# A change to a kernel

A Trainium2 kernel in raw Bass. Each change is traced through the code before it is run; then its result is given, and at the end why.

## The inputs

From the reference program:

~~~python
D_MODEL = 1024
BATCH = 1
SEQ = 512
DEPTH = 2
DEC_BATCH = 8
DEC_SEQ = 8
PAST_LEN = 2048
PAGE_SIZE = 128
HEAD_DIM = 64
A_HEADS = 8
A_KV_HEADS = 2
IDX_HEADS = 8
IDX_DIM = 64
TOPK_MAX = 256
B_HEADS = 8
C_HEADS = 8
C_KV_HEADS = 4
D_FF = 4 * D_MODEL
ROPE_THETA = 10000.0
NORM_EPS = 1e-6
SUBLN_EPS = 1e-5
Q_BLOCK = 128
A_Q_W = A_HEADS * HEAD_DIM
A_KV_W = A_KV_HEADS * HEAD_DIM
IDX_Q_W = IDX_HEADS * IDX_DIM
B_W = B_HEADS * HEAD_DIM
AB_SECTIONS = (A_Q_W, A_KV_W, A_KV_W, IDX_Q_W, IDX_DIM, IDX_HEADS, B_W, B_W, B_W)
AB_IN_W = A_Q_W + 2 * A_KV_W + IDX_Q_W + IDX_DIM + IDX_HEADS + 3 * B_W
AB_OUT_W = A_Q_W + B_W
C_Q_W = C_HEADS * 2 * HEAD_DIM
C_KV_W = C_KV_HEADS * 2 * HEAD_DIM
C_IN_W = C_Q_W + 2 * C_KV_W
kernel_name = 'hybrid_dsa_stickbreak_diffattn_step'
~~~

The reference program's inputs, by name, type and shape:

~~~text
x_prompt: float32 [1, 512, 1024]
x_sample: float32 [8, 8, 1024]
cache_a_k: float32 [1, 160, 128, 2, 64]
cache_a_v: float32 [1, 160, 128, 2, 64]
cache_a_kidx: float32 [1, 160, 128, 64]
cache_b_k: float32 [1, 160, 128, 8, 64]
cache_b_v: float32 [1, 160, 128, 8, 64]
cache_c_k: float32 [1, 160, 128, 4, 128]
cache_c_v: float32 [1, 160, 128, 4, 128]
page_table: int32 [8, 16]
norm_mix_pre: float32 [2, 1024]
norm_mix_post: float32 [2, 1024]
norm_ffn_pre: float32 [2, 1024]
norm_ffn_post: float32 [2, 1024]
w_in_ab: float32 [1, 1024, 2888]
w_out_ab: float32 [1, 1024, 1024]
w_in_c: float32 [1, 1024, 2048]
w_out_c: float32 [1, 1024, 1024]
c_lambda_q1: float32 [1, 64]
c_lambda_k1: float32 [1, 64]
c_lambda_q2: float32 [1, 64]
c_lambda_k2: float32 [1, 64]
c_subln: float32 [1, 128]
w_up: float32 [2, 1024, 4096]
w_down: float32 [2, 4096, 1024]
~~~

## The kernel

This version passes the check below. Parts that the changes do not touch are left out, as marked.

~~~python
import math
from contextlib import ExitStack
import concourse.bass as bass
import numpy as np
from concourse import mybir
F32 = mybir.dt.float32
I32 = mybir.dt.int32
ALU = mybir.AluOpType
ACT = mybir.ActivationFunctionType
AX = mybir.AxisListType
ds = bass.ds
P = 128
D = 1024
KD = D // P
SEQ = 512
NB, NQ = 8, 8
NS = NB * NQ
T = SEQ + NS
TH = T // 2
PAGES = 16
GP = 4
HD = 64
SCALE = HD ** -0.5
BIG = 1.0e30
EPS, SUB_EPS = 1e-6, 1e-5
LAMBDA_INIT = 0.8 - 0.6 * math.exp(-0.3 * 1)
KEYS = PAGES * P
KN = KEYS + NS
KPAD = KEYS + P
TOP_PROMPT, TOP_SAMPLE = 128, 256
HALF = KEYS // 2
IW = HALF + NS
OFF = [0, 128, 384, 768]
PW = 1280
N_AB, N_C, N_UP, N_OUT = 18, 12, 32, 8
RING = 4
G_AB = 0
# ... lines 38 to 45 left out
O_AB = 0
# ... lines 47 to 51 left out
O_UP1 = O_OUT1 + N_OUT
O_DN1 = O_UP1 + N_UP
# ... lines 54 to 60 stand in the diff
for _n, _w in CONST:
    COFF[_n] = CW
    CW += _w
def constants():
    c = np.zeros((P, CW), np.float32)
    def put(name, value):
        c[:value.shape[0], COFF[name]:COFF[name] + value.shape[1]] = value
    put("ident", np.eye(P))
    rot = np.zeros((P, P))
# ... lines 70 to 85 left out
    kb, kq = np.arange(NS)[None, :] // NQ, np.arange(NS)[None, :] % NQ
# ... lines 87 to 94 left out
    put("sel_b", ((q // 64 == j // 8) & (q % 8 == j % 8)) * 1.0)
    put("sel_c", (((q // 16) % 2 == j // 8) & (q % 8 == j % 8)) * 1.0)
# ... lines 97 to 105 stand in the diff
    put("topk_neg", np.array([[2 * IW - TOP_SAMPLE + 1] + [w - TOP_PROMPT + 1 for w in (256, 384, 512)]] * P))
    return c
def trunk(nc, x_t, weights, w_v_ab, w_v_c, gains, subln, lambdas, const, pages, kidx, kv_ab, kv_c,
          y_t, ak_t, ik_t, bk_t, v_ab, ck_t, v_c):
    with ExitStack() as ctx:
        def sb(name, width, dt=F32):
            return ctx.enter_context(nc.sbuf_tensor(name, [P, width], dt))
        def sem(name):
            return ctx.enter_context(nc.semaphore(name))
        n_phys = kidx.shape[0]
        cst = sb("cst", CW)
        C = {n: cst[:, COFF[n]:COFF[n] + w] for n, w in CONST}
# ... lines 118 to 120 left out
        hs = sb("hs", KD * T)[:].rearrange("p (c t) -> p c t", c=KD)
# ... lines 122 to 129 left out
        def area(start, width):
            return arena[:, start:start + width]
# ... lines 132 to 135 left out
        KVR = 4
        GW = GP * 640
        kv_ring = area(RNG0, KVR * GW).rearrange("p (s x) -> p s x", s=KVR)
        sqs0 = sb("sqs", 2 * T)
# ... lines 140 to 145 stand in the diff
        vt = area(vt0, 5 * VW).rearrange("p (t w) -> p t w", t=5)
        per0 = vt0 + 5 * VW
        pen_s = area(per0, IW)
        pen_p = area(per0 + IW, PW)
        tr0 = per0 + IW + PW
        wv = area(RNG0, KD * VW).rearrange("p (k w) -> p k w", k=KD)
# ... lines 152 to 155 left out
        wvc = area(RNG0, KD * 512).rearrange("p (k w) -> p k w", k=KD)
        ps = [ctx.enter_context(nc.psum_tensor(f"ps{i}", [P, 1024], F32)) for i in range(4)]
        loads = sem("loads")
        wv_landed = sem("wv_landed")
        w_landed = [sem(f"w_landed{i}") for i in range(RING)]
        w_used = sem("w_used")
        dense_out = sem("dense_out")
        rot_done, rope_done = sem("rot_done"), sem("rope_done")
        sq_ready, sq_used = sem("sq_ready"), sem("sq_used")
        rstd_ready = sem("rstd_ready")
        relu_sq = sem("relu_sq")
        vtok_ready, vtok_out = sem("vtok_ready"), sem("vtok_out")
        ready0 = sem("ready0")
        kidx_landed = sem("kidx_landed")
        kv_landed = [sem(f"kv_landed{i}") for i in range(KVR)]
        kv_free = sem("kv_free")
        stored = sem("stored")
# ... lines 173 to 179 stand in the diff
        i_staged, i_qk, i_relu, i_add = sem("i_staged"), sem("i_qk"), sem("i_relu"), sem("i_add")
        PH = {"I": {n: sem(f"pI_{n}") for n in ("staged", "qk", "read", "soft")}}
        for kind in "ABC":
            PH[kind] = {n: sem(f"p{kind}_{n}") for n in
                        ("staged", "q_staged", "qk", "read", "max", "exp", "expo", "soft", "turned", "turn_out", "pv", "out")}
        SM = {}
        for kind in ("ab", "c"):
            SM[kind] = {n: sem(f"s{kind}_{n}") for n in
                        ("staged", "qk", "out_a", "out_b", "max", "prob", "sp1", "sp2", "sp3", "prob_b", "turned",
                         "turn_a", "turn_b", "pv", "weighed", "picked", "done")}
        def prompt_buffers(start, turned):
            o = {}
            at = start
            for name, w in (("q", 1024), ("k", 2048), ("s", 2048), ("e", 2048)):
                o[name] = area(at, w).rearrange("p (r x) -> p r x", r=2)
                at += w
            o["pt"] = area(turned, 2048).rearrange("p (r x) -> p r x", r=2)
            o["v"] = sqs0[:, 0:1024].rearrange("p (r x) -> p r x", r=2)
# ... lines 198 to 204 stand in the diff
        LAST_READ = {"A": "read", "B": "expo", "C": "exp"}
        EARLY = "AC"
# ... lines 207 to 215 left out
        def unit_of(kind, it, t, back):
# ... lines 217 to 219 left out
            r, i = UNITS_OF[kind][u % n]
            return body, r, i, u % n, it * n + (u + 1)
        s_a = area(tr0, KPAD)
# ... lines 223 to 236 stand in the diff
        sub_r = area(trc, 2 * T).rearrange("p (s t) -> p s t", s=2)
        om_c = area(trc + 4 * KPAD, 1024).rearrange("p (e x) -> p e x", e=2)
        assert trc + 4 * KPAD + 1024 + 1280 <= RNG0
        kx = [area(tr0, 4096), area(RNG0 + KD * VW, 4096)]
        assert RNG0 + KD * VW + 4096 <= arena.shape[-1]
        ti = tr0 + 4096
        relu_s = area(ti, 2 * IW).rearrange("p (s x) -> p s x", s=2)
# ... lines 244 to 258 stand in the diff
        def _(sp):
            sp.dma_start(cst[:], const).then_inc(loads, 16)
# ... lines 261 to 265 left out
            sp.dma_start(wv, w_v_ab).then_inc(wv_landed, 16)
# ... lines 267 to 296 left out
        def _(pool):
            def stream(g0, g1):
                def block(g, slot):
                    if not isinstance(g, int) or g >= RING:
                        pool.wait_ge(w_used, g - (RING - 1))
                    src = weights[g] if isinstance(g, int) else weights[ds(g, 1)].rearrange("o p x -> (o p) x")
                    pool.dma_start(wring[:, slot], src.rearrange("p (k m) -> p k m", k=KD)).then_inc(w_landed[slot], 16)
# ... lines 304 to 306 left out
                rounds = (g1 - start) // RING
# ... lines 308 to 311 left out
                    block(g, g % RING)
            def stage(kind, bufs):
# ... lines 314 to 320 stand in the diff
                        v0, k_in = ds(v0, P), src[:, ds(kc, 1), 0:SEQ].rearrange("p o t -> p (o t)")
                    pool.tensor_copy(bufs["v"][:, r].rearrange("p (t x) -> p t x", t=4), vw[:, 0:4, v0])
# ... lines 323 to 326 left out
                    pool.sem_inc(ph["staged"], 1)
                for r in range(2):
                    chunk(0, r)
                with pool.Fori(1, BODIES[kind]) as it:
                    for r in range(2):
                        pool.wait_ge(ph["pv"], it * 8 + (4 * r - 4))
                        pool.sem_inc(slot_free, 1)
# ... lines 334 to 338 left out
                    pool.memset(bufs["k"][0:64, r, 512:1024], 0.0)
                    pool.drain()
# ... lines 341 to 354 stand in the diff
        def halves(t):
            return t[:].rearrange("p (h x) -> p h x", h=2)[:, :, 0:TH]
        def two(ap):
            return ap.rearrange("p (h x) -> p h x", h=2)
        @block.tensor
        def _(pe):
# ... lines 361 to 383 left out
            def dense(g0, o0, n_out, inp, sub=1, peel=0, after=None):
                per = 4 if sub == 1 else 2
                rounds = (n_out - peel) // per
                left = n_out - peel - rounds * per
                def straight(j0, j1):
                    for j in range(j0, j1):
                        output(g0 + j * sub, o0 + j, g0 + j * sub, o0 + j, inp, sub, True)
# ... lines 391 to 396 stand in the diff
                        if after:
                            after(i * per + j, j, False)
                straight(n_out - left, n_out)
            def rotate(o0, r0, src):
                def rot(j, jstat, static):
                    if static and jstat == 0:
                        return
                    pe.wait_ge(dense_out, j + o0)
                    if not static or r0 + jstat >= 2:
                        pe.wait_ge(rope_done, j + (r0 - 1))
                    for h in range(2):
                        mm = pe.matmul(ps[2][:, h * 512:h * 512 + TH], C["rot"],
                                       src[:, jstat - 1, h * TH:(h + 1) * TH] if static
                                       else src[:, ds(j - 1, 1), h * TH:(h + 1) * TH].rearrange("p o t -> p (o t)"),
                                       start=True, stop=True)
                    mm.then_inc(rot_done, 1)
                return rot
            def token_major(v0, w, width, landed_n):
                pe.wait_ge(wv_landed, landed_n)
                for t in range(5):
                    m = P if t < 4 else NS
                    if t >= 2:
                        pe.wait_ge(vtok_out, v0 + t - 1)
                    out = ps[2 + t % 2]
                    for k in range(KD):
                        mm = pe.matmul(out[0:m, 0:512], hs[:, k, t * P:t * P + m], w[:, k, 0:512],
                                       start=(k == 0), stop=(k == KD - 1))
                    if width > 512:
                        for k in range(KD):
                            mm = pe.matmul(out[0:m, 512:width], hs[:, k, t * P:t * P + m], w[:, k, 512:width],
                                           start=(k == 0), stop=(k == KD - 1))
                    mm.then_inc(vtok_ready, 1)
# ... lines 429 to 441 left out
            def prompt(kind, bufs, v_static=None, before=None):
# ... lines 443 to 478 left out
                                mm = pe.transpose(to, p_tile, C["ident"])
# ... lines 480 to 482 left out
                def sums(it, t, exists, back):
# ... lines 484 to 489 left out
                    at = (u % 2) * 512
# ... lines 491 to 507 left out
                pipeline(pe, kind, 2 if kind in EARLY else 3, step)
# ... lines 509 to 527 stand in the diff
                    mm = pe.matmul(t[:, lo:lo + w], C["zeros"], cst[:, 0:w], start=first, stop=not first)
                return mm
            clear(True)
            pe.wait_ge(kidx_landed, 16 * NB * PAGES)
            with pe.Fori(0, NB // 2) as p:
                for s in range(2):
                    pe.wait_ge(i_staged, p * 2 + (s + 1))
                    if s == 1:
# ... lines 536 to 561 stand in the diff
                sm = SM["ab"]
                pe.wait_ge(sm["staged"], p + 1)
                for e in range(2):
                    for g in range(5):
# ... lines 566 to 571 left out
                        if g < 4:
                            pe.wait_ge(kv_landed[g], p * 256 + 64 * (e + 1))
                            slot = kv_ring[:, g].rearrange("p (n x) -> p n x", n=GP)
# ... lines 575 to 581 stand in the diff
                                      start=(c == 0), stop=(c == 3))
                        mm = pe.matmul(ps[0][64 * e:64 * e + 64, lo:lo + w], qz_a[:, e], ka, start=True, stop=False)
                        if g < 4:
                            mm.then_inc(kv_free, 1)
                        pe.matmul(ps[0][64 * e:64 * e + 64, lo:lo + w], sel_e[:, e, min(g // 2, 1)], pen, start=False,
                                  stop=True).then_inc(sm["qk"], 1)
                for m in range(10):
# ... lines 589 to 598 left out
                    src = s_a if m < 5 else z_b
# ... lines 600 to 629 left out
            def block_tail(layer, ni, g_out, o_out, g_up, o_up, g_dn, o_dn):
# ... lines 631 to 633 left out
                pe.wait_ge(h_ready, KD * (2 * layer + 2))
# ... lines 635 to 640 left out
            pe.wait_ge(h_ready, KD * 3)
# ... lines 642 to 649 stand in the diff
            def sample_c(p):
                sm = SM["c"]
                pe.wait_ge(sm["staged"], p + 1)
                for e in range(2):
                    for g in range(5):
# ... lines 655 to 659 left out
                        if g < 4:
                            pe.wait_ge(kv_landed[g], p * 256 + (1024 + 64 * (e + 1)))
                            slot = kv_ring[:, g, 0:GP * 512].rearrange("p (n x) -> p n x", n=GP)
                            kc = [slot[:, :, P * c:P * (c + 1)] for c in range(4)]
                        else:
                            kc = [qc[:, 8 + c, SEQ:T] for c in range(4)]
# ... lines 666 to 715 left out
        def _(act):
            def norm(ni, src):
# ... lines 718 to 722 left out
                for k in range(KD):
                    if 8 * ni + k >= 2:
                        act.wait_ge(sq_used, 8 * ni + k - 1)
                    act.activation(sqs[:, k % 2], src[:, k], ACT.Square).then_inc(sq_ready, 1)
                act.wait_ge(sq_used, 8 * ni + 8)
# ... lines 728 to 743 stand in the diff
                ph, units, n = PH["I"], UNITS_OF["I"], len(UNITS_OF["I"])
                with act.Fori(0, BODIES["I"]) as it:
                    for t in range(n):
                        w = (units[t][1] + 1) * P
                        act.wait_ge(ph["qk"], it * n + (t + 1))
# ... lines 749 to 752 left out
                        act.activation(z, psv, ACT.Relu, scale=SCALE).then_inc(ph["read"], 1)
            def prompt(kind, bufs):
                ph = PH[kind]
                streams = 1 if kind == "C" else 2
# ... lines 757 to 763 stand in the diff
                def turned_out(it, t, exists):
                    if not exists(2):
                        return
                    _, r, i, u, count = unit_of(kind, it, t, 2)
                    w = (i + 1) * P
                    act.wait_ge(ph["turned"], count)
                    if exists(4):
                        act.wait_ge(ph["pv"], count - 2)
                    if streams == 2:
                        act.activation(both(bufs["pt"][:, u % 2], w), both(ps[2][:], w), ACT.Copy).then_inc(ph["turn_out"], 1)
                    else:
                        act.activation(bufs["pt"][:, u % 2, 0:w], ps[2][:, 0:w], ACT.Copy).then_inc(ph["turn_out"], 1)
# ... lines 776 to 778 left out
                def step(it, t, exists):
# ... lines 780 to 801 left out
                    if kind == "B" and exists(1):
                        _, r, i, u, count = unit_of(kind, it, t, 1)
                        act.wait_ge(ph["expo"], count)
# ... lines 805 to 815 left out
            act.wait_ge(ready0, 1)
# ... lines 817 to 831 stand in the diff
                    act.wait_ge(i_add, p * 2 + (s + 1))
# ... lines 833 to 838 stand in the diff
                sm = SM["ab"]
                act.wait_ge(sm["staged"], p + 1)
                for m in range(10):
# ... lines 842 to 844 left out
                    act.wait_ge(sm["qk"], p * 10 + (m + 1))
                    act.activation(z_b[64 * e:64 * e + 64, g * 512:g * 512 + w], ps[1][64 * e:64 * e + 64, lo:lo + w],
                                   ACT.Copy, scale=SCALE).then_inc(sm["out_b"], 1)
                act.wait_ge(sm["max"], p + 1)
                act.activation(s_a[:, 0:KN], s_a[:, 0:KN], ACT.Exp, bias=small[:, 16:17],
                               accum_out=small[:, 18:19]).then_inc(sm["prob"], 1)
# ... lines 851 to 863 left out
            def tail(g_out, o_out, ni, g_up, o_up, g_dn, o_dn):
# ... lines 865 to 867 left out
                if ni == 1:
                    act.wait_ge(stored, 80)
                else:
                    act.wait_ge(stored, 128)
# ... lines 872 to 874 left out
            tail(G_OUT0, O_OUT0, 1, G_UP0, O_UP0, G_DN0, O_DN0)
# ... lines 876 to 882 stand in the diff
            prompt("C", PB1)
            with act.Fori(0, NB // 2) as p:
                sm = SM["c"]
                act.wait_ge(sm["staged"], p + 1)
                for m in range(10):
# ... lines 888 to 890 left out
                    act.wait_ge(sm["qk"], p * 10 + (m + 1))
                    act.activation(s_c[:, e, g * 512:g * 512 + w], ps[0][:, lo:lo + w], ACT.Copy,
                                   scale=SCALE).then_inc(sm["out_a"], 1)
                    if m == 9 or m == 6:
                        e = 0 if m == 6 else 1
                        act.wait_ge(sm["max"], p * 2 + (e + 1))
                        act.activation(s_c[:, e, 0:KN], s_c[:, e, 0:KN], ACT.Exp, bias=small[:, 16 + e:17 + e],
                                       accum_out=small[:, 18 + e:19 + e]).then_inc(sm["prob"], 1)
# ... lines 899 to 912 left out
        def _(dve):
# ... lines 914 to 925 left out
            def rotate(n, n0, r0, dst):
                with dve.Fori(0, n) as j:
                    dve.wait_ge(rot_done, j + (r0 + 1))
                    x = dst[:, ds(j + n0, 1)].rearrange("p o t -> p (o t)")
                    dve.tensor_tensor(two(rope_t), halves(ps[2]), two(C["sin"]), ALU.mult)
                    dve.tensor_tensor(x, x, C["cos"], ALU.mult)
                    dve.drain()
                    dve.tensor_tensor(x, x, rope_t, ALU.add).then_inc(rope_done, 1)
                    dve.drain()
            def token_major(v0, dst, width):
                for t in range(5):
                    m = P if t < 4 else NS
                    dve.wait_ge(vtok_ready, v0 + t + 1)
                    dve.tensor_copy(dst[0:m, t, 0:width], ps[2 + t % 2][0:m, 0:width]).then_inc(vtok_out, 1)
            def square(layer, n0):
                with dve.Fori(0, N_UP) as j:
                    dve.wait_ge(dense_out, j + (n0 + 1))
                    u = U[:, ds(j, 1)].rearrange("p o t -> p (o t)")
                    dve.tensor_tensor(u, u, u, ALU.mult).then_inc(relu_sq, 1)
            def prompt_indexer(bufs):
                ph, units, n = PH["I"], UNITS_OF["I"], len(UNITS_OF["I"])
# ... lines 947 to 957 stand in the diff
                        r, i = units[t]
                        w = (i + 1) * P
                        dve.wait_ge(ph["read"], it * n + (t + 1))
# ... lines 961 to 1022 left out
                                op = dve.tensor_scalar(diag[:, s * P:(s + 1) * P], C["ident"], st[:, 4 + s:5 + s], None, ALU.mult)
                        else:
                            dve.scalar_tensor_tensor(st[:, 6:7], st[:, 5:6], small[:, 3:4], st[:, 2:3], ALU.mult, ALU.mult)
                            op = dve.tensor_scalar(diag[:, 0:P], C["ident"], st[:, 4:5], None, ALU.mult)
# ... lines 1027 to 1062 left out
            dve.sem_inc(lam_sum, 1)
# ... lines 1064 to 1067 left out
            dve.tensor_scalar(lam, lam, LAMBDA_INIT, None, ALU.add)
            dve.drain()
# ... lines 1070 to 1089 stand in the diff
                for s in range(2):
                    b = p * 2 + s
                    dve.wait_ge(i_add, b + 1)
# ... lines 1093 to 1099 stand in the diff
                    dve.tensor_copy(wz[64:128, s, ds(b * 16 + 8, 8)], w2[64:128, ds(b * 8, 8)])
                    dve.drain()
                    dve.sem_inc(i_staged, 1)
            dve.wait_ge(i_add, NB + 3)
# ... lines 1104 to 1123 stand in the diff
            dve.memset(thr_i, 0)
            dve.memset(cand_i, 1 << 30)
            dve.memset(bit_i, 1 << 30)
            dve.drain()
            dve.tensor_scalar(sgn, keep_f, 2.0, -1.0, ALU.mult, ALU.add)
# ... lines 1129 to 1175 stand in the diff
            dve.memset(qz0[:, 0:1024], 0.0)
            dve.memset(s_a[:, KN:KPAD], 0.0)
# ... lines 1178 to 1180 left out
            with dve.Fori(0, NB // 2) as p:
                for e in range(2):
# ... lines 1183 to 1191 stand in the diff
                            dve.tensor_copy(sel_e[:, e, h, x * 8:(x + 1) * 8], C["ident"][:, at])
                dve.drain()
                dve.sem_inc(sm["staged"], 1)
                for m in range(10):
# ... lines 1196 to 1198 left out
                    dve.wait_ge(sm["qk"], p * 10 + (m + 1))
                    dve.tensor_scalar(s_a[64 * e:64 * e + 64, g * 512:g * 512 + w], ps[0][64 * e:64 * e + 64, lo:lo + w],
                                      SCALE, None, ALU.mult).then_inc(sm["out_a"], 1)
# ... lines 1202 to 1204 left out
                for e in range(2):
                    rows = slice(64 * e, 64 * e + 64)
# ... lines 1207 to 1291 left out
            for k in range(KD):
                dve.wait_ge(sub_rstd, k + 1)
                dve.scalar_tensor_tensor(hs[:, k], hs[:, k], small[:, 9:10], sub_r[:, k % 2], ALU.mult, ALU.mult).then_inc(sub_done, 1)
            tail(1, 5, O_UP1)
def kernel(x_prompt, x_sample, cache_a_k, cache_a_v, cache_a_kidx, cache_b_k, cache_b_v, cache_c_k, cache_c_v,
# ... lines 1297 to 1300 left out
    def flat(a, *shape):
        return np.asarray(a).reshape(shape)
# ... lines 1303 to 1309 stand in the diff
    up, down = np.asarray(w_up), np.asarray(w_down)
    def blocks(w):
# ... lines 1312 to 1349 left out
    rows = [(ak_n.T, (2, HD)), (v_n[:, :P], (2, HD)), (ik_n.T, (HD,)), (tokens(bk_n), (8, HD)), (v_n[:, P:], (8, HD)),
            (tokens(ck_n), (4, 2 * HD)), (vc_n, (4, 2 * HD))]
# ... lines 1352 to 1355 left out
~~~

## The check

Each version is built for the chip and then run in the instruction-level simulator with its race detector on. The run must end, and the outputs must be finite and agree with the reference within bounds. A version can fail by a data race, a semaphore race, a deadlock, NaN or inf, wrong values, a read of memory that it has not written, or a refusal by the build. The simulator fills memory that was never written with NaN and refuses most reads of bytes that still belong to an earlier tile. The race detector takes semaphore waits and drains, with what follows from them, as order. Queue order serves between TensorE's matmuls and transposes, except in the row-tile case below; on another engine it does not order a compute instruction's write after an earlier compute instruction's read, whatever the distance. It also counts as data races, when nothing orders them, two engines on one PSUM bank and 32-partition quadrant, reads included; two matmuls from different row tiles of one tiling mode into one bank and quadrant; and two Pool instructions in which different Q7 cores both read or both write the same 16 partitions, the cores being counted from each operand's start partition. A wait on an engine's compute instruction covers its earlier compute instructions. Most reads of SBUF or PSUM bytes last written under another tensor's name are refused, padding included.

## Change 1, to the kernel above

~~~diff
--- before.py
+++ after.py
@@ -54,7 +54,7 @@
 CONST = [("ident", 128), ("rot", 128), ("ones", 128), ("zeros", 128), ("cos", T), ("sin", T),
          ("tri", 128), ("strict", 128), ("mask_i", NS), ("mask_b", NB * NS), ("mask_c", NB * NS),
          ("expand", 128), ("qmask", NS), ("sel_a", 64), ("sel_b", 16), ("sel_c", 16),
-         ("kvmask", 2), ("bmask", 8), ("cmask", 4), ("pairs", 128), ("prefix", 128),
+         ("kvmask", 2), ("bmask", 8), ("cmask", 4),
          ("coef", 2), ("topk", 4), ("topk_neg", 4)]
 COFF = {}
 CW = 0
@@ -97,9 +97,6 @@
     put("kvmask", ((q // 32) % 2 == np.arange(2)[None, :]) * 1.0)
     put("bmask", ((q // 8) % 8 == np.arange(8)[None, :]) * 1.0)
     put("cmask", (q // 32 == np.arange(4)[None, :]) * 1.0)
-    same = (q // 16 == k // 16) & (q % 8 == k % 8)
-    put("pairs", same * 1.0)
-    put("prefix", (same & ((q // 8) % 2 == 0) & ((k // 8) % 2 == 1)) * 1.0)
     comp = (q // 8) % 2
     put("coef", np.concatenate([comp == 0, -1.0 * (comp == 1)], axis=1) * 1.0)
     put("topk", np.array([[TOP_SAMPLE] + [TOP_PROMPT] * 3] * P))
@@ -140,6 +137,8 @@
         sqs = sqs0[:].rearrange("p (s t) -> p s t", s=2)
         rstd = sb("rstd", T)
         rope_t = sqs[:, 0]
+        IQ, IK, AQ, AK, BQ, BK = 0, 4, 5, 9, 10, 14
+        N_I = IK + 1
         VW = 648
         qk = area(0, 18 * T).rearrange("p (c t) -> p c t", c=18)
         vt0 = 18 * T
@@ -173,7 +172,6 @@
         h_ready, x_ready = sem("h_ready"), sem("x_ready")
         sub_sq, sub_stat, sub_rstd, sub_done = sem("sub_sq"), sem("sub_stat"), sem("sub_rstd"), sem("sub_done")
         lam_sum, lam_exp = sem("lam_sum"), sem("lam_exp")
-        sel_cnt, sel_sum = sem("sel_cnt"), sem("sel_sum")
         sel_done = sem("sel_done")
         slot_free = sem("slot_free")
         iw_a, iw_b = sem("iw_a"), sem("iw_b")
@@ -198,7 +196,7 @@
             o["st"] = small[:, 32:48]
             assert at <= RNG0
             return o
-        PB0 = prompt_buffers(tr0, 5 * T)
+        PB0 = prompt_buffers(tr0, 0)
         PB1 = prompt_buffers(trc, trc + 7168)
         UNITS_OF = {kind: [(r, i) for r in range(2) for i in range(1 if kind == "I" else 0, 4)] for kind in "IABC"}
         BODIES = {"I": 2, "A": 2, "B": 2, "C": 4}
@@ -223,14 +221,15 @@
         z_b = area(tr0 + KPAD, KPAD)
         e_b = area(tr0 + 2 * KPAD, KPAD)
         pt_a = area(tr0 + 2 * KPAD, KPAD)
-        pt_b = area(5 * T, KPAD)
+        pt_b = area(0, KPAD)
         assert tr0 + 3 * KPAD <= RNG0
         qz0 = area(tr0 + 3 * KPAD, 1024)
         assert tr0 + 3 * KPAD + 1024 <= RNG0
         qz_a = qz0[:, 0:128].rearrange("p (e x) -> p e x", e=2)
         qz_b = qz0[:, 128:768].rearrange("p (e x) -> p e x", e=2)
         sel_e = qz0[:, 768:1024].rearrange("p (e h x) -> p e h x", e=2, h=2)
-        om = area(5 * T + KPAD, 640)
+        om = area(KPAD, 640)
+        assert KPAD + 640 <= N_I * T
         s_c = area(trc, 2 * KPAD).rearrange("p (e x) -> p e x", e=2)
         pt_c = area(trc + 2 * KPAD, 2 * KPAD).rearrange("p (e x) -> p e x", e=2)
         qz_c = area(trc + 4 * KPAD + 1024, 1280).rearrange("p (e x) -> p e x", e=2)
@@ -244,15 +243,16 @@
         qz_i = area(ti + 2 * IW, 256).rearrange("p (s x) -> p s x", s=2)
         wz = area(ti + 256 + 2 * IW, 256).rearrange("p (s x) -> p s x", s=2)
         w2 = area(ti + 512 + 2 * IW, NS)
-        wt8 = area(ti + 512 + 2 * IW + NS, NS)
+        iw_t = sqs[0:8, 1]
         assert ti + 512 + 2 * IW + 2 * NS <= RNG0
-        flip_s = area(tr0, IW)
-        flip_p = area(tr0 + IW, PW)
-        junk = area(tr0 + IW + PW, IW)
-        cum = area(tr0 + 2 * IW + PW, IW)
-        selw = area(tr0 + 3 * IW + PW, 64)
+        SEL_W = [IW] + [(i + 1) * P for i in range(1, 4)]
+        SEL_AT = [sum(SEL_W[:j]) for j in range(5)]
+        flip, junk, cum = ([area(at + SEL_AT[j], SEL_W[j]) for j in range(4)] for at in (0, tr0, tr0 + SEL_AT[4]))
+        assert SEL_AT[4] <= 4 * T
+        selw = area(tr0 + 2 * SEL_AT[4], 64)
         cnt, sgn, kk, thr_b, keep_f, above, rest = (selw[:, 4 * j:4 * j + 4] for j in range(7))
         init_s = selw[:, 40:41]
+        other = selw[:, 41:42]
         cand_i, thr_i, bit_i, keep_i = (isel[:, 4 * j:4 * j + 4] for j in range(4))
         block = ctx.enter_context(nc.Block())
         @block.sync
@@ -314,7 +314,7 @@
                 ph = PH[kind]
                 src, vw = (qc, vtc) if kind == "C" else (qk, vt)
                 def chunk(it, r):
-                    kc, v0 = (it * 2 + (14 + r), it * 256 + (r * P + P)) if kind == "B" else (it + 8, it * P)
+                    kc, v0 = (it * 2 + (BK + r), it * 256 + (r * P + P)) if kind == "B" else (it + 8, it * P)
                     if isinstance(it, int):
                         v0, k_in = slice(v0, v0 + P), src[:, kc, 0:SEQ]
                     else:
@@ -341,14 +341,15 @@
             stream(0, G_OUT0 + RING)
             pool.wait_ge(sel_done, 1)
             clear_keys(PB0, 2)
+            pool.wait_ge(rope_done, 10)
             for s in range(2):
-                pool.tensor_copy(PB0["k"][64 * s:64 * s + 64, 0, s * 512:(s + 1) * 512], qk[64 * s:64 * s + 64, 4, 0:SEQ])
+                pool.tensor_copy(PB0["k"][64 * s:64 * s + 64, 0, s * 512:(s + 1) * 512], qk[64 * s:64 * s + 64, AK, 0:SEQ])
                 pool.drain()
             pool.sem_inc(PH["A"]["staged"], 1)
             pool.wait_ge(PH["A"]["qk"], 16)
             stage("B", PB0)
             stream(G_OUT0 + RING, G_OUT1 + RING)
-            pool.wait_ge(vtok_out, 11)
+            pool.wait_ge(vtok_out, 10)
             clear_keys(PB1, 2)
             stage("C", PB1)
             stream(G_OUT1 + RING, G_ALL)
@@ -391,6 +392,9 @@
                         if after:
                             after(j, j, True)
                 straight(0, peel)
+                if rounds == 0:
+                    straight(peel, n_out)
+                    return
                 with pe.Fori(0, rounds) as i:
                     for j in range(peel, peel + per):
                         output((i, per * sub), i * per + (o0 + j), g0 + j * sub, o0 + j, inp, sub, False)
@@ -509,19 +513,22 @@
             pe.wait_ge(loads, 96)
             norm_stats(0)
             pe.wait_ge(h_ready, KD)
-            dense(G_AB, O_AB, 10, hs, peel=2, after=rotate(O_AB, 0, qk))
-            rotate(O_AB, 0, qk)(10, 10, True)
-            dense(G_AB + 10, O_AB + 10, 8, hs)
-            pe.wait_ge(rope_done, 10)
-            token_major(0, wv, VW, 16)
+            dense(G_AB, O_AB, N_I, hs, peel=N_I, after=rotate(O_AB, 0, qk))
+            rotate(O_AB, 0, qk)(N_I, N_I, True)
+            pe.wait_ge(wv_landed, 16)
+            for k in range(KD):
+                for h in range(2):
+                    mm = pe.matmul(ps[3][0:8, h * 512:h * 512 + TH], wv[:, k, 640:648], hs[:, k, h * TH:(h + 1) * TH],
+                                   start=(k == 0), stop=(k == KD - 1))
+            mm.then_inc(iw_a, 1)
+            pe.wait_ge(dense_out, N_I)
+            pe.wait_ge(iw_b, 1)
+            for t in range(4):
+                pe.transpose(ps[0][:, t * 8:(t + 1) * 8], iw_t[:, t * P:(t + 1) * P], C["ident"][0:8, 0:8])
+            pe.matmul(ps[0][:, 512:512 + NS], C["expand"][0:8, :], iw_t[:, SEQ:T], start=True, stop=True).then_inc(iw_a, 1)
+            pe.wait_ge(iw_b, 2)
+            pe.wait_ge(rope_done, N_I)
             pe.sem_inc(i_add, 2)
-            pe.wait_ge(vtok_out, 6)
-            pe.sem_inc(kv_free, 2)
-            pe.wait_ge(dense_out, N_AB)
-            pe.transpose(ps[0][0:8, 0:NS], vt[0:NS, 4, 640:648], C["ident"][0:NS, 0:NS]).then_inc(iw_a, 1)
-            pe.wait_ge(iw_b, 1)
-            pe.matmul(ps[0][:, 512:512 + NS], C["expand"][0:8, :], wt8[0:8, :], start=True, stop=True).then_inc(iw_a, 1)
-            pe.wait_ge(iw_b, 2)
             parts = [(ps[0], 0, 512), (ps[0], 512, 512), (ps[1], 0, NS)]
             def clear(first):
                 for t, lo, w in parts:
@@ -536,26 +543,26 @@
                         pe.wait_ge(i_relu, p * 2 + 1)
                     for h in range(2):
                         pe.matmul(ps[2][:, h * 512:(h + 1) * 512], qz_i[:, s], kx[s][:, ds(p * 1024 + h * 512, 512)], start=True, stop=True)
-                    pe.matmul(ps[3][:, 0:NS], qz_i[:, s], qk[:, 9, SEQ:T], start=True, stop=True).then_inc(i_qk, 1)
+                    pe.matmul(ps[3][:, 0:NS], qz_i[:, s], qk[:, IK, SEQ:T], start=True, stop=True).then_inc(i_qk, 1)
                 for s in range(2):
                     pe.wait_ge(i_relu, p * 2 + (s + 1))
                     for (t, lo, w), at in zip(parts, (0, 512, HALF)):
                         mm = pe.matmul(t[:, lo:lo + w], wz[:, s], relu_s[:, s, at:at + w], start=False, stop=False)
                     mm.then_inc(i_add, 1)
             clear(False).then_inc(i_add, 1)
-            pe.wait_ge(i_relu, NB)
-            pe.sem_inc(kv_free, KVR - 2)
             prompt_indexer(PB0)
-            for j in range(1):
-                pe.wait_ge(sel_cnt, 1)
-                pe.matmul(ps[3][:, 0:1], C["pairs"], cnt[:, 0:1], start=True, stop=True).then_inc(sel_sum, 1)
-            with pe.Fori(0, 31) as b:
-                pe.wait_ge(sel_cnt, b + 2)
-                pe.matmul(ps[3][:, 0:1], C["pairs"], cnt[:, 0:1], start=True, stop=True).then_inc(sel_sum, 1)
-            pe.wait_ge(sel_cnt, 33)
-            pe.matmul(ps[3][:, 0:1], C["pairs"], cnt[:, 0:1], start=True, stop=True).then_inc(sel_sum, 1)
-            pe.wait_ge(sel_cnt, 34)
-            pe.matmul(ps[3][:, 0:1], C["prefix"], cnt[:, 0:1], start=True, stop=True).then_inc(sel_sum, 1)
+            pe.wait_ge(PH["I"]["read"], len(UNITS_OF["I"]) * BODIES["I"])
+            dense(G_AB + N_I, O_AB + N_I, N_AB - N_I, hs, peel=1)
+            token_major(0, wv, 640, 16)
+            pe.sem_inc(kv_free, KVR)
+            pe.wait_ge(dense_out, N_AB)
+            pe.wait_ge(vtok_out, 5)
+            with pe.Fori(0, AK + 1 - AQ) as j:
+                pe.wait_ge(rope_done, j + N_I)
+                for h in range(2):
+                    mm = pe.matmul(ps[2][:, h * 512:h * 512 + TH], C["rot"],
+                                   qk[:, ds(j + AQ, 1), h * TH:(h + 1) * TH].rearrange("p o t -> p (o t)"), start=True, stop=True)
+                mm.then_inc(rot_done, 1)
             prompt("A", PB0, v_static=vt)
             prompt("B", PB0, before="A")
             def sample_ab(p):
@@ -575,7 +582,7 @@
                             ka, kb = slot[:, :, 0:P], [slot[:, :, P * (c + 1):P * (c + 2)] for c in range(4)]
                             pen = pen_s[:, (g % 2) * 512:(g % 2 + 1) * 512]
                         else:
-                            ka, kb = qk[:, 4, SEQ:T], [qk[:, 14 + c, SEQ:T] for c in range(4)]
+                            ka, kb = qk[:, AK, SEQ:T], [qk[:, BK + c, SEQ:T] for c in range(4)]
                             pen = pen_s[:, HALF:IW]
                         for c in range(4):
                             pe.matmul(ps[1][64 * e:64 * e + 64, lo:lo + w], qz_b[:, e, c * 64:(c + 1) * 64], kb[c],
@@ -642,8 +649,8 @@
             dense(G_C, O_C, N_C, hs, peel=4, after=rotate(O_C, 10, qc))
             rotate(O_C, 10, qc)(12, 12, True)
             pe.wait_ge(rope_done, 22)
-            token_major(6, wvc, 512, 32)
-            pe.wait_ge(vtok_out, 11)
+            token_major(5, wvc, 512, 32)
+            pe.wait_ge(vtok_out, 10)
             pe.sem_inc(kv_free, KVR)
             pe.wait_ge(dense_out, O_C + N_C)
             prompt("C", PB1)
@@ -728,16 +735,16 @@
                 act.activation(two(rstd[:, 0:T]), halves(ps[3]), ACT.Ln, bias=eps, scale=1.0 / D)
                 act.drain()
                 act.activation(rstd[:, 0:T], rstd[:, 0:T], ACT.Exp, scale=-0.5).then_inc(rstd_ready, 1)
-            def outputs(g0, o0, n_out, dst, func, sub=1):
+            def outputs(g0, o0, n_out, dst, func, sub=1, d0=0):
                 per = 4 if sub == 1 else 2
                 rounds = n_out // per
                 def one(g, o, j, static_j, jreg):
                     act.wait_ge(w_used, g)
-                    to = dst[:, static_j] if jreg is None else dst[:, ds(jreg, 1)].rearrange("p o t -> p (o t)")
-                    act.activation(two(to), halves(ps[j % 2]), func).then_inc(dense_out, 1)
+                    to = dst[:, d0 + static_j] if jreg is None else dst[:, ds(jreg, 1)].rearrange("p o t -> p (o t)")
+                    act.activation(two(to), halves(ps[(o0 + j) % 2]), func).then_inc(dense_out, 1)
                 with act.Fori(0, rounds) as i:
                     for j in range(per):
-                        one(i * (per * sub) + (g0 + (j + 1) * sub), None, o0 + j, j, i * per + j)
+                        one(i * (per * sub) + (g0 + (j + 1) * sub), None, o0 + j, j, i * per + (j + d0))
                 for j in range(rounds * per, n_out):
                     one(g0 + (j + 1) * sub, None, o0 + j, j, None)
             def prompt_indexer(bufs):
@@ -757,7 +764,7 @@
                 def both(t, w):
                     return t.rearrange("p (s x) -> p s x", s=2)[:, :, 0:w]
                 def stage_q(it, r):
-                    c = it * 2 + ({"A": 0, "B": 10, "C": 0}[kind] + r)
+                    c = it * 2 + ({"A": AQ, "B": BQ, "C": 0}[kind] + r)
                     src = qc if kind == "C" else qk
                     q = src[:, c, 0:SEQ] if isinstance(c, int) else src[:, ds(c, 1), 0:SEQ].rearrange("p o t -> p (o t)")
                     act.activation(bufs["q"][:, r, 0:512], q, ACT.Copy, scale=SCALE).then_inc(ph["q_staged"], 1)
@@ -817,15 +824,9 @@
             act.wait_ge(lam_sum, 1)
             act.activation(small[:, 12:14], small[:, 10:12], ACT.Exp).then_inc(lam_exp, 1)
             norm(0, xs)
-            outputs(G_AB, O_AB, N_AB, qk, ACT.Copy)
-            act.wait_ge(rope_done, 10)
-            act.wait_ge(vtok_out, 5)
-            act.drain()
-            act.dma_start(ak_t, qk[:, 4, :]).then_inc(stored, 16)
-            act.dma_start(ik_t, qk[0:64, 9, :]).then_inc(stored, 16)
-            act.dma_start(bk_t, qk[:, 14:18, :]).then_inc(stored, 16)
-            act.dma_start(v_ab[0:SEQ, :].rearrange("(t p) w -> p t w", p=P), vt[:, 0:4, 0:640]).then_inc(stored, 16)
-            act.dma_start(v_ab[SEQ:T, :], vt[0:NS, 4, 0:640]).then_inc(stored, 16)
+            outputs(G_AB, O_AB, N_I, qk, ACT.Copy)
+            act.wait_ge(iw_a, 1)
+            act.activation(two(iw_t), halves(ps[3])[0:8], ACT.Copy, scale=8 ** -0.5).then_inc(iw_b, 1)
             with act.Fori(0, NB // 2) as p:
                 for s in range(2):
                     act.wait_ge(i_qk, p * 2 + (s + 1))
@@ -833,6 +834,18 @@
                     act.activation(relu_s[:, s, 0:HALF], ps[2][:], ACT.Relu, scale=SCALE)
                     act.activation(relu_s[:, s, HALF:IW], ps[3][:, 0:NS], ACT.Relu, scale=SCALE).then_inc(i_relu, 1)
             prompt_indexer(PB0)
+            outputs(G_AB + N_I, O_AB + N_I, N_AB - N_I, qk, ACT.Copy, d0=N_I)
+            for t in range(5):
+                m = P if t < 4 else NS
+                act.wait_ge(vtok_ready, t + 1)
+                act.activation(vt[0:m, t, 0:640], ps[2 + t % 2][0:m, 0:640], ACT.Copy).then_inc(vtok_out, 1)
+            act.wait_ge(rope_done, 10)
+            act.drain()
+            act.dma_start(ak_t, qk[:, AK, :]).then_inc(stored, 16)
+            act.dma_start(ik_t, qk[0:64, IK, :]).then_inc(stored, 16)
+            act.dma_start(bk_t, qk[:, BK:BK + 4, :]).then_inc(stored, 16)
+            act.dma_start(v_ab[0:SEQ, :].rearrange("(t p) w -> p t w", p=P), vt[:, 0:4, 0:640]).then_inc(stored, 16)
+            act.dma_start(v_ab[SEQ:T, :], vt[0:NS, 4, 0:640]).then_inc(stored, 16)
             prompt("A", PB0)
             prompt("B", PB0)
             with act.Fori(0, NB // 2) as p:
@@ -876,7 +889,7 @@
             norm(4, xs)
             outputs(G_C, O_C, N_C, qc, ACT.Copy)
             act.wait_ge(rope_done, 22)
-            act.wait_ge(vtok_out, 11)
+            act.wait_ge(vtok_out, 10)
             act.dma_start(ck_t, qc[:, 8:12, :]).then_inc(stored, 16)
             act.dma_start(v_c[0:SEQ, :].rearrange("(t p) w -> p t w", p=P), vtc[:, 0:4, :]).then_inc(stored, 16)
             act.dma_start(v_c[SEQ:T, :], vtc[0:NS, 4, :]).then_inc(stored, 16)
@@ -947,11 +960,11 @@
                 dve.drain()
                 dve.memset(bufs["k"][64:128, 0, 0:512], 0.0)
                 dve.memset(bufs["k"][0:64, 0, 512:1024], 0.0)
-                dve.tensor_copy(bufs["k"][0:64, 0, 0:512], qk[0:64, 9, 0:SEQ])
-                dve.tensor_copy(bufs["k"][64:128, 0, 512:1024], qk[64:128, 9, 0:SEQ])
+                dve.tensor_copy(bufs["k"][0:64, 0, 0:512], qk[0:64, IK, 0:SEQ])
+                dve.tensor_copy(bufs["k"][64:128, 0, 512:1024], qk[64:128, IK, 0:SEQ])
                 with dve.Fori(0, BODIES["I"]) as it:
                     for r in range(2):
-                        dve.tensor_copy(bufs["q"][:, r, 0:512], qk[:, ds(it * 2 + (5 + r), 1), 0:SEQ].rearrange("p o t -> p (o t)"))
+                        dve.tensor_copy(bufs["q"][:, r, 0:512], qk[:, ds(it * 2 + (IQ + r), 1), 0:SEQ].rearrange("p o t -> p (o t)"))
                     dve.drain()
                     dve.sem_inc(ph["staged"], 1)
                     for t in range(n):
@@ -1070,20 +1083,15 @@
             dve.tensor_scalar(small[:, 3:4], lam, -1.0, None, ALU.mult)
             dve.scalar_tensor_tensor(wrow[:, 0:1], C["coef"][:, 1:2], lam, C["coef"][:, 0:1], ALU.mult, ALU.add)
             pre_norm(0)
-            rotate(10, 0, 0, qk)
+            rotate(N_I, 0, 0, qk)
             dve.memset(vt[64:128, 4, :], 0.0)
-            token_major(0, vt, VW)
-            dve.drain()
-            dve.tensor_scalar(vt[:, :, 640:648], vt[:, :, 640:648], 8 ** -0.5, None, ALU.mult)
             dve.memset(pen_p, 0.0)
             dve.memset(qz_i, 0.0)
             dve.drain()
-            dve.sem_inc(vtok_out, 1)
             for i in range(4):
                 dve.tensor_copy(pen_p[:, OFF[i] + i * P:OFF[i] + (i + 1) * P], C["tri"])
-            dve.wait_ge(iw_a, 1)
-            dve.tensor_copy(wt8[0:8, :], ps[0][0:8, 0:NS]).then_inc(iw_b, 1)
             dve.wait_ge(iw_a, 2)
+            dve.tensor_copy(vt[:, 0:4, 640:648], ps[0][:, 0:32].rearrange("p (t h) -> p t h", t=4))
             dve.tensor_tensor(w2, ps[0][:, 512:512 + NS], C["qmask"], ALU.mult).then_inc(iw_b, 1)
             dve.drain()
             with dve.Fori(0, NB // 2) as p:
@@ -1093,7 +1101,7 @@
                     for half in range(2):
                         to = qz_i[64 * half:64 * half + 64, s, 64 * half:64 * half + 64].rearrange("p (c o q) -> p c o q", c=4, o=2)
                         for o in range(2):
-                            dve.tensor_copy(to[:, :, o, :], qk[64 * o:64 * o + 64, 5:9, ds(b * NQ + SEQ, NQ)])
+                            dve.tensor_copy(to[:, :, o, :], qk[64 * o:64 * o + 64, IQ:IQ + 4, ds(b * NQ + SEQ, NQ)])
                     dve.memset(wz[:, s], 0.0)
                     dve.drain()
                     dve.tensor_copy(wz[0:64, s, ds(b * 16, 8)], w2[0:64, ds(b * 8, 8)])
@@ -1104,20 +1112,28 @@
             dve.tensor_copy(pen_s[:, 0:HALF], ps[0][:])
             dve.tensor_tensor(pen_s[:, HALF:IW], ps[1][:, 0:NS], C["mask_i"], ALU.add)
             prompt_indexer(PB0)
-            probs = [(pen_s, flip_s, 0)] + [(pen_p[:, OFF[i]:OFF[i] + (i + 1) * P], flip_p[:, OFF[i]:OFF[i] + (i + 1) * P], i)
-                                            for i in range(1, 4)]
-            def count(which, scalar, op):
-                for a, f, j in probs:
-                    x = f if which else a
-                    w = x.shape[-1]
-                    s = scalar if isinstance(scalar, float) else scalar[:, j:j + 1]
-                    dve.tensor_scalar(junk[:, 0:w], x, s, None, op, ALU.add, accum_out=cnt[:, j:j + 1])
-                    dve.drain()
-                dve.sem_inc(sel_cnt, 1)
-            dve.drain()
-            count(False, 0.0, ALU.is_ge)
-            dve.wait_ge(sel_sum, 1)
-            dve.tensor_copy(cnt[:, 0:1], ps[3][:, 0:1])
+            scores = [pen_s] + [pen_p[:, OFF[i]:OFF[i] + (i + 1) * P] for i in range(1, 4)]
+            swap = [i ^ 8 for i in range(32)]
+            def count(src, scalar, op, out=junk):
+                for j in range(4):
+                    x = scalar if isinstance(scalar, float) else scalar[:, j:j + 1]
+                    dve.tensor_scalar(out[j], src[j], x, None, op, ALU.add, accum_out=cnt[:, j:j + 1])
+                dve.drain()
+                dve.stream_shuffle(other, cnt[:, 0:1], swap)
+                dve.drain()
+            def search_round():
+                count(flip, cand_i.bitcast(F32), ALU.is_ge)
+                dve.tensor_scalar(keep_f[:, 0:1], cnt[:, 0:1], other, kk[:, 0:1], ALU.add, ALU.is_ge)
+                dve.tensor_tensor(keep_f[:, 1:4], cnt[:, 1:4], kk[:, 1:4], ALU.is_ge)
+                dve.tensor_scalar(bit_i, bit_i, 1, None, ALU.logical_shift_right)
+                dve.drain()
+                dve.copy_predicated(thr_i, keep_f.bitcast(I32), cand_i)
+                dve.drain()
+                dve.tensor_tensor(cand_i, thr_i, bit_i, ALU.bitwise_or)
+                dve.drain()
+            dve.drain()
+            count(scores, 0.0, ALU.is_ge)
+            dve.tensor_tensor(cnt[:, 0:1], cnt[:, 0:1], other, ALU.add)
             dve.drain()
             dve.tensor_tensor(keep_f, cnt, C["topk"], ALU.is_ge)
             dve.tensor_tensor(kk, C["topk"], C["topk_neg"], ALU.subtract)
@@ -1129,47 +1145,37 @@
             dve.tensor_tensor(kk, kk, keep_f, ALU.mult)
             dve.drain()
             dve.tensor_tensor(kk, kk, C["topk_neg"], ALU.add)
-            for a, f, j in probs:
-                dve.tensor_scalar(f, a, sgn[:, j:j + 1], None, ALU.mult)
-            dve.drain()
-            with dve.Fori(0, 31) as b:
-                count(True, cand_i.bitcast(F32), ALU.is_ge)
-                dve.wait_ge(sel_sum, b + 2)
-                dve.tensor_copy(cnt[:, 0:1], ps[3][:, 0:1])
-                dve.tensor_scalar(bit_i, bit_i, 1, None, ALU.logical_shift_right)
-                dve.drain()
-                dve.tensor_tensor(keep_f, cnt, kk, ALU.is_ge)
-                dve.drain()
-                dve.copy_predicated(thr_i, keep_f.bitcast(I32), cand_i)
-                dve.drain()
-                dve.tensor_tensor(cand_i, thr_i, bit_i, ALU.bitwise_or)
-                dve.drain()
+            for j in range(4):
+                dve.tensor_scalar(flip[j], scores[j], sgn[:, j:j + 1], None, ALU.mult)
+            dve.drain()
+            search_round()
+            with dve.Fori(0, 6):
+                for _ in range(5):
+                    search_round()
             dve.tensor_tensor(thr_b, thr_i.bitcast(F32), sgn, ALU.mult)
             dve.drain()
-            count(False, thr_b, ALU.is_gt)
-            dve.wait_ge(sel_sum, 33)
-            dve.tensor_copy(cnt[:, 0:1], ps[3][:, 0:1])
+            count(scores, thr_b, ALU.is_gt)
+            dve.tensor_tensor(cnt[:, 0:1], cnt[:, 0:1], other, ALU.add)
             dve.drain()
             dve.tensor_tensor(rest, C["topk"], cnt, ALU.subtract)
             dve.drain()
-            for a, f, j in probs:
-                dve.tensor_scalar(f, a, thr_b[:, j:j + 1], None, ALU.is_equal, ALU.add, accum_out=cnt[:, j:j + 1])
-            dve.drain()
-            dve.sem_inc(sel_cnt, 1)
-            dve.wait_ge(sel_sum, 34)
-            dve.tensor_copy(init_s, ps[3][:, 0:1])
-            dve.drain()
-            for a, f, j in probs:
-                w = a.shape[-1]
-                dve.tensor_tensor_scan(cum[:, 0:w], f, f, init_s if j == 0 else 0.0, ALU.add, ALU.bypass)
-                dve.drain()
-                dve.scalar_tensor_tensor(f, cum[:, 0:w], rest[:, j:j + 1], f, ALU.is_le, ALU.mult)
-                dve.drain()
-                dve.scalar_tensor_tensor(f, a, thr_b[:, j:j + 1], f, ALU.is_gt, ALU.add)
-                dve.drain()
-                dve.tensor_scalar(a, f, -1.0, BIG, ALU.add, ALU.mult)
-                dve.drain()
+            count(scores, thr_b, ALU.is_equal, out=flip)
+            dve.scalar_tensor_tensor(init_s, other, -1.0, C["coef"][:, 1:2], ALU.mult, ALU.mult)
+            dve.drain()
+            for j in range(4):
+                dve.tensor_tensor_scan(cum[j], flip[j], flip[j], init_s if j == 0 else 0.0, ALU.add, ALU.bypass)
+            dve.drain()
+            for j in range(4):
+                dve.scalar_tensor_tensor(flip[j], cum[j], rest[:, j:j + 1], flip[j], ALU.is_le, ALU.mult)
+            dve.drain()
+            for j in range(4):
+                dve.scalar_tensor_tensor(flip[j], scores[j], thr_b[:, j:j + 1], flip[j], ALU.is_gt, ALU.add)
+            dve.drain()
+            for j in range(4):
+                dve.tensor_scalar(scores[j], flip[j], -1.0, BIG, ALU.add, ALU.mult)
+            dve.drain()
             dve.sem_inc(sel_done, 1)
+            rotate(AK + 1 - AQ, AQ, N_I, qk)
             prompt("A", PB0)
             prompt("B", PB0)
             dve.wait_ge(stored, 80)
@@ -1183,9 +1189,9 @@
                     tok = ds(p * 16 + (e * NQ + SEQ), NQ)
                     for o in range(2):
                         rows = slice(64 * o, 64 * o + 64)
-                        dve.tensor_copy(qz_a[rows, e, 32 * o:32 * o + 32].rearrange("p (c q) -> p c q", c=4), qk[rows, 0:4, tok])
+                        dve.tensor_copy(qz_a[rows, e, 32 * o:32 * o + 32].rearrange("p (c q) -> p c q", c=4), qk[rows, AQ:AQ + 4, tok])
                         dve.tensor_copy(qz_b[rows, e, 0:320].rearrange("p (c x) -> p c x", c=4)[:, :, 8 * o:8 * o + 8],
-                                        qk[rows, 10:14, tok])
+                                        qk[rows, BQ:BQ + 4, tok])
                     for h in range(2):
                         at = ds(p * 32 + (e * 16 + h * 8), 8)
                         for x in range(8):
@@ -1303,7 +1309,7 @@
     order = np.concatenate([np.concatenate([np.arange(64) + 64 * h, np.arange(64) + 64 * (h + 4)]) for h in range(4)])
     w_ab = flat(w_in_ab, D, -1)
     a_q, a_k, a_v, i_q, i_k, i_w, b_q, b_k, b_v = np.split(w_ab, np.cumsum([512, 128, 128, 512, 64, 8, 512, 512]), axis=1)
-    cols_ab = np.concatenate([a_q[:, order], a_k, i_q, i_k, i_k, b_q, b_k], axis=1)
+    cols_ab = np.concatenate([i_q, i_k, i_k, a_q[:, order], a_k, b_q, b_k], axis=1)
     w_c = flat(w_in_c, D, -1)
     out_ab = flat(w_out_ab, D, D)
     out_ab = np.concatenate([out_ab[:512][order], out_ab[512:]])
~~~

### Trace

1. Hunks in the diff's order.
- `CONST` and `constants`: `pairs` and `prefix` removed.
- Layout: `IQ, IK, AQ, AK, BQ, BK = 0, 4, 5, 9, 10, 14`, `N_I = 5`; semaphores `sel_cnt` and `sel_sum` removed.
- `PB0`'s `pt`, `pt_b` and `om` move down by `5 * T`; `flip` at 0, `junk` at `tr0` and `cum` at `tr0 + SEL_AT[4]`, `other` in `selw`, `iw_t` in `sqs[0:8, 1]`.
- Pool: `BK`, `AK`, a wait on `rope_done` 10, `vtok_out` 10.
- PE: `dense` returns early at zero rounds; indexer columns first, index weights by matmul into `ps[3]` and transposes into `ps[0]`; 13 outputs, token-major values and the A rotation follow `prompt_indexer`; `kv_free` raised once.
- ACT: `outputs` gains `d0` and another bank index; it evacuates the index weights and values, and stores later.
- DVE: `rotate` split 5 + 5, selection through `stream_shuffle`, loops batched.
- Host: `cols_ab` reordered.

2. Are the removed names still used? The four `sel_sum` waits go together with the PE matmuls that raised them, and the `sel_cnt` waits with the DVE increments. `prefix` is replaced by `other` times -1.0 times `C["coef"][:, 1:2]`. With `coef` column 1 equal to -1 on odd groups, `init_s` is `other` on odd groups and 0 on even ones, as the prefix matrix gave. `i ^ 8` pairs lanes differing in bit 3 inside 32, which matches `pairs`.

3. Does `flip` fit over live columns? `SEL_AT[4]` is 1088 + 256 + 384 + 512 = 2240, and 4 * 576 = 2304. It covers only the `IQ` columns, which DVE itself copies during the sample staging and `prompt_indexer`; a drain stands before the first `flip` write. `IK` at 2304 survives for `ik_t`. `KPAD + 640` is 2816, under 2880; `pt_b` and `om` therefore do cover `IK`, and the `stored` wait of 80 in DVE precedes the sample phase. `PB0`'s `pt` of 2048 columns ends before 2304.

4. First dense call: `dense(G_AB, O_AB, N_I, hs, peel=N_I, ...)`. `rounds` is 0, `straight(0, 5)` issues outputs 0 to 4, and `straight(5, 5)` is empty. The hook does rotations 0 to 3 and the extra call does 4: five `rot_done`, matched by DVE `rotate(N_I, 0, 0, qk)`. ACT takes one round of four plus one, `dense_out` 5. The counts agree.

5. Index weights. PE writes `ps[3][0:8]` after `h_ready`, which follows `rstd_ready` and so ACT's reading of `ps[3]`. ACT waits `iw_a` 1 and writes `iw_t`; `rope_t` is the other half of `sqs`. PE waits `dense_out` 5 and `iw_b` 1 before the transposes into `ps[0]`, whose last reader was output 4. DVE waits `iw_a` 2, reads both banks and raises `iw_b` to 2, and PE waits that before `clear(True)`. Each transpose, [8, 128] to [128, 8] with an 8 by 8 identity, is legal. This part holds.

6. Is the bank that ACT reads in `outputs` still the one PE wrote? The signature is `def one(g, o, j, static_j, jreg)`, and the call is `one(..., None, o0 + j, j, i * per + (j + d0))`. Inside, `j` is thus already `o0 + j_local`. The new line reads `halves(ps[(o0 + j) % 2])`, that is, bank `(2 * o0 + j_local) % 2`, which is the parity of `j_local` alone. The old line, `ps[j % 2]`, gave the parity of `o0 + j_local`.

7. Trips with `o0 = O_AB = 0`: local 0, 1, 4 give `ps[0]`, `ps[1]`, `ps[0]` as before. The visible even offsets change nothing either. The new call `outputs(G_AB + N_I, O_AB + N_I, N_AB - N_I, qk, ACT.Copy, d0=N_I)` has `o0 = 5`: local 0, output 5, gives (5 + 5) % 2 = 0, so `ps[0]`; local 1 gives 11 % 2 = 1, `ps[1]`; the last, local 12, gives `ps[0]`.

8. Which bank does PE use for output 5? The body of `output` is left out. Its arguments are `g0 + j * sub` and `o0 + j`, never the local index. In the passing code `dense(G_AB, O_AB, 10, hs, peel=2, ...)` issued static index 5 with `g0 = o0 = 0`, so the same 5 and 5, and ACT read that from `ps[5 % 2]`, `ps[1]`. The new call passes 5 and 5 again. Output 5 therefore goes to `ps[1]`, output 6 to `ps[0]`, opposite to ACT throughout; the loop stride of 4 keeps the parity.

9. What follows on the machine? PE finishes output 5 in `ps[1]` and `w_used` reaches 6. ACT's `wait_ge(w_used, 6)` passes and it reads `ps[0]`, which holds stale indexer sums. PE's output 6 writes `ps[0]`. With two alternating buffers, the output before it in its slot was output 4, so a `dense_out` wait on that lets it proceed (the exact wait is unseen). A wait on output 5 would serialise the double buffer. Nothing then orders ACT's copy of `ps[0]` against PE's accumulation into the same bank and quadrants. The Trainium skill's PSUM page counts any two engines on one bank and quadrant together as a collision. If some wait did hide this, columns 5 to 17 would still be wrong.

10. Does `pe.sem_inc(kv_free, KVR)` directly after `token_major(0, wv, 640, 16)` release `wv` too early? `wv` and `kv_ring` both start at `RNG0`. The old code waited `vtok_out` 6 first, so every matmul on `wv` was known complete. Now the last wait is `vtok_out` 3 at t = 4, leaving tiles 3 and 4 possibly in flight, and `wait_ge(vtok_out, 5)` stands after the increment. The Trainium skill's PSUM page says a sequencer-only increment can fire while earlier matmuls still run. The DMA into `kv_ring` may then overwrite `wv` while it is read. The lowering of `sem_inc` and the loading loop are not printed, so this is a second, less certain race.

11. The remaining places, briefly. A rotation: PE waits `rope_done` `j + 5` for j = 0 to 4, DVE `rotate(5, 5, 5, qk)` waits `rot_done` 6 to 10, giving `rope_done` 10 for Pool and ACT. `vtok_out` totals 5, then 10, matching `token_major(5, ...)`. Search rounds number 1 + 6 * 5 = 31. `cols_ab` matches the new indices.

12. Weighing: the doubled `o0` is met on every schedule and reverses the banks for all thirteen late outputs. Its first sign should be ACT reading a PSUM bank that PE is writing; wrong values are the runner-up should an unseen wait separate them. The early `kv_free` release points to the same class. The forecast is a data race.

Verdict before the run: it fails with a data race (chance of passing: 4 in 100).

### Result

The version failed with a data race.

~~~text
PsumBankConflict: PSUM bank conflict (core 0): Activation READ(ps0) and the earlier PE WRITE(ps0) both use PSUM bank 0, partitions 0-31, and nothing orders them: the earlier instruction is PE instruction #222 and engine Activation is only synchronized with PE instructions through #221.
Prior Instruction I-2273 :  PE Matmult wait:S[w_landed2]>=R[PE_tmp_2270] out=[dt.float32@ps0_set:[[1024, 128], [1, 288]]] in=[dt.float32@hs_set:[[4608, 128], [1, 288]], dt.float32@wring_set+2048:[[4096, 128], [1, 128]]] start_tensor_calc=True stop_tensor_calc=False tile_size=(128, 128) tile_position=(0, 0) 
Current Instruction I-5084 : ACT Activation out=[dt.float32@arena_set:R[Activation_tmp_5082][[33768, 128], [1, 576]]] in=[dt.float32@ps0_set:[[1024, 128], [512, 2], [1, 288]], 0, 1, 0] func=ActivationFunctionType.Copy  update:S[dense_out]++1
~~~

## Trying a fix

Steps 6 to 9 found it: PE instruction #222 writes ps0 from ring slot 2, output 6, while Activation I-5084, ordered only through #221, reads ps0 for output 5. The bank index needs `o0` once. Step 10's early `kv_free` is mended too: `vtok_out` 5 must precede it.

~~~diff
--- before.py
+++ after.py
@@ -555,7 +555,7 @@
             dense(G_AB + N_I, O_AB + N_I, N_AB - N_I, hs, peel=1)
             token_major(0, wv, 640, 16)
-            pe.sem_inc(kv_free, KVR)
             pe.wait_ge(dense_out, N_AB)
             pe.wait_ge(vtok_out, 5)
+            pe.sem_inc(kv_free, KVR)
             with pe.Fori(0, AK + 1 - AQ) as j:
                 pe.wait_ge(rope_done, j + N_I)
@@ -742,5 +742,5 @@
                     act.wait_ge(w_used, g)
                     to = dst[:, d0 + static_j] if jreg is None else dst[:, ds(jreg, 1)].rearrange("p o t -> p (o t)")
-                    act.activation(two(to), halves(ps[(o0 + j) % 2]), func).then_inc(dense_out, 1)
+                    act.activation(two(to), halves(ps[j % 2]), func).then_inc(dense_out, 1)
                 with act.Fori(0, rounds) as i:
                     for j in range(per):
~~~

ACT again reads `ps[1]` for output 5 and `ps[0]` for output 6, as in the passing kernel; `d0` still places the columns. `kv_free` keeps its total and now follows all reads of `wv`; neither wait ahead of it needs the key ring, so no cycle appears. The selection by `stream_shuffle` and the moved areas have not been reached by the run; a fault there is the main risk, though their counts and extents agree on paper. Chance of passing: 80 in 100.

The patched version passed the check.

The run confirms the bank index and the patched whole. It cures the fault: ACT takes the finished bank again. The `kv_free` hunk was not tested alone, and the loads that wait on `kv_free` are left out above, so its need is unproven. "have not been reached by the run" is not shown: DVE's selection waits for none of the late outputs and may already have begun. The patched version was not run on a chip.

## Why change 1 failed

The deciding rule comes from the message and from the Trainium skill's PSUM page: two engines on one bank and quadrant need an order between them. Before the change `ps[j % 2]`, with `j` already the output's index, kept ACT on the bank that its `w_used` wait covers. The fault would count on a chip too: for overlapping accesses that page measured wrong reads and status 1004, and even without overlap ACT would copy the wrong bank.

The trace in hindsight. The forecast was right. Steps 6 to 9 decided it. The body of `output` is left out, so step 8 inferred PE's bank from the arguments and the passing code, and step 9 assumed an unseen `dense_out` wait. The message shows output 6 going to `ps0` with nothing to order it against ACT's read, which is as much as the verdict needs. In step 3 only `om` reaches the `IK` columns: `pt_b` ends at column 2176, before 2304. The conclusion there does not change. Step 3's "a drain stands before the first `flip` write" is borne out by the printed `dve.drain()` lines between `prompt_indexer(PB0)` and that write. Step 10's early release was never shown by a run: the patched version moves that increment behind `pe.wait_ge(vtok_out, 5)` and passes, which does not prove the move necessary.

To carry over. When a helper's buffer index gains an offset, check what its callers already pass in, and try an offset that is not a multiple of the number of buffers. Here there are two buffers, so an offset added twice is invisible while every offset is even.
